# A change to a kernel

A Trainium2 kernel in raw Bass. Each change is traced through the code before it is run; then its result is given, and at the end why.

## The inputs

From the reference program:

~~~python
D_MODEL = 1024
BATCH = 1
SEQ = 256
DEPTH = 2
CHUNK = 64
Q_BLOCK = 128
EPS = 1e-6
FOX_HEAD_DIM = 64
FOX_WIDTH = D_MODEL // 4
FOX_HEADS = FOX_WIDTH // FOX_HEAD_DIM
HGRN_KEY_DIM = 128
HGRN_WIDTH = D_MODEL // 2
HGRN_HEADS = HGRN_WIDTH // 128
HGRN_VAL_DIM = HGRN_WIDTH // HGRN_HEADS
HGRN_FORGET_DIM = HGRN_HEADS * HGRN_KEY_DIM
S5_WIDTH = D_MODEL // 4
S5_GROUP = 16
S5_GROUPS = S5_WIDTH // S5_GROUP
S5_STATE = 64
MIX_WIDTH = FOX_WIDTH + HGRN_WIDTH + S5_WIDTH
D_FF = 2816
IN_SIZES = [FOX_WIDTH, FOX_WIDTH, FOX_WIDTH, FOX_HEADS,
            HGRN_FORGET_DIM, HGRN_FORGET_DIM, HGRN_WIDTH, HGRN_WIDTH,
            S5_WIDTH]
IN_WIDTH = sum(IN_SIZES)
IN_SPLITS = [int(v) for v in np.cumsum(IN_SIZES)[:-1]]
kernel_name = "hybrid_fox_hgrn2_s5_macaron"
~~~

The reference program's inputs, by name, type and shape:

~~~text
x: float32 [1, 256, 1024]
ffn1_norm: float32 [2, 1024]
ffn1_w_gate: float32 [2, 1024, 2816]
ffn1_w_up: float32 [2, 1024, 2816]
ffn1_w_down: float32 [2, 2816, 1024]
mix_norm: float32 [2, 1024]
w_in: float32 [2, 1024, 3076]
fox_f_bias: float32 [2, 4]
fox_q_gain: float32 [2, 64]
fox_k_gain: float32 [2, 64]
hgrn_lb: float32 [2, 512]
hgrn_o_gain: float32 [2, 512]
s5_lambda_re: float32 [2, 16, 64]
s5_lambda_im: float32 [2, 16, 64]
s5_log_step: float32 [2, 16]
s5_B_re: float32 [2, 16, 64, 16]
s5_B_im: float32 [2, 16, 64, 16]
s5_C_re: float32 [2, 16, 16, 64]
s5_C_im: float32 [2, 16, 16, 64]
s5_D: float32 [2, 256]
s5_glu_w: float32 [2, 256, 256]
s5_glu_b: float32 [2, 256]
w_out: float32 [2, 1024, 1024]
ffn2_norm: float32 [2, 1024]
ffn2_w_gate: float32 [2, 1024, 2816]
ffn2_w_up: float32 [2, 1024, 2816]
ffn2_w_down: float32 [2, 2816, 1024]
~~~

## The kernel

This version passes the check below. Parts that the changes do not touch are left out, as marked.

~~~python
from contextlib import ExitStack
import numpy as np
import concourse.bass as bass
from concourse import mybir
F32 = mybir.dt.float32
F32R = mybir.dt.float32r
U8 = mybir.dt.uint8
ALU = mybir.AluOpType
ACT = mybir.ActivationFunctionType
AX = mybir.AxisListType
P = 128
DEPTH = 2
T = 256
D = 1024
KT = D // P
# ... lines 16 to 41 left out
for _name, _n in [("gain_mix", KT), ("gain_ffn2", KT), ("gain_next", KT), ("lam_re", S5_TILES),
                  ("lam_im", S5_TILES), ("log_step", S5_TILES), ("lb_logit", 2 * HEADS), ("later_layer", 1),
                  ("o_gain", HEADS), ("skip", 2), ("glu_b", 2), ("q_gain", 1), ("k_gain", 1), ("f_bias", 1),
                  ("w_forget", KT * FOX_HEADS), ("query_rows", 2), ("key_rows", 2 * FOX_HEADS), ("b_re", 2 * P), ("b_im", 2 * P),
# ... lines 46 to 65 left out
        self.engine, self.sem, self.base, self.per_layer, self.n = engine, sem, layer * per_layer, per_layer, 0
# ... lines 67 to 76 left out
def build(nc, xT, stream, params, gain0, consts, masks, out):
    ctx = ExitStack()
    with ctx:
# ... lines 80 to 84 left out
        x = sb("x", [P, KT, T])
        h_hi = sb("h_hi", [P, KT, T], F32R)
        h_lo = sb("h_lo", [P, KT, T], F32R)
        in_hi = [sb(f"in_hi{s}", [P, 512], F32R) for s in range(QUARTERS)]
        in_lo = [sb(f"in_lo{s}", [P, 512], F32R) for s in range(QUARTERS)]
        forget_w = sb("forget_w", [P, KT * BLK])
# ... lines 91 to 96 left out
        g0 = sb("g0", [P, KT])
# ... lines 98 to 121 left out
        xg = sb("xg", [P, KT, 2, T], F32R, ffn_mem)
# ... lines 123 to 176 left out
        ps = ctx.enter_context(nc.psum_tensor("ps", [P, 8 * 512], F32))
        def bank(b, n=1):
# ... lines 179 to 211 left out
        units_done = sem("units_done")
# ... lines 213 to 226 left out
        x_ready = sem("x_ready")
        acc_done = sem("acc_done")
# ... lines 229 to 237 left out
        out_stored = sem("out_stored")
# ... lines 239 to 279 left out
        cum_ready = sem("cum_ready")
        heads_cleared = sem("heads_cleared")
        sc_done = sem("sc_done")
        sc_read = sem("sc_read")
        max_ready = sem("max_ready")
        exp_done = sem("exp_done")
        p_ready = sem("p_ready")
        pt_done = sem("pt_done")
        pt_act = sem("pt_act")
        pt_dve = sem("pt_dve")
        fo_done = sem("fo_done")
        o_done = sem("o_done")
        osq_ready = sem("osq_ready")
        osum_done = sem("osum_done")
        ones_rounded = sem("ones_rounded")
        osq_hi_ready = sem("osq_hi_ready")
        osq_lo_ready = sem("osq_lo_ready")
        oln = sem("oln")
        orn_ready = sem("orn_ready")
        bg_ready = sem("bg_ready")
        orn_scaled = sem("orn_scaled")
        hgrn_hi_ready = sem("hgrn_hi_ready")
        hgrn_lo_ready = sem("hgrn_lo_ready")
        s5_hi_ready = sem("s5_hi_ready")
        s5_lo_ready = sem("s5_lo_ready")
        fox_hi_ready = sem("fox_hi_ready")
        fox_lo_ready = sem("fox_lo_ready")
        mix_hgrn = sem("mix_hgrn")
        def folded(f, i):
            return 0 < i < ITERS - 1 and (f > 0 or i > 1)
        def folds(f, i):
            return sum(folded(g, j) for g in range(f + 1) for j in range(ITERS if g < f else i + 1))
        block = ctx.enter_context(nc.Block())
        @block.sync
        def _(sp):
            for q in range(QUARTERS):
                for s in range(2):
                    c = slice(q * 512, (q + 1) * 512)
                    sp.dma_start(raw[s][:, c], stream[s, :, c]).then_inc(first_loaded[q], 16)
            def load(n, slot):
                sp.dma_start(raw[slot][:, :], stream[bass.ds(n, 1), :, :].rearrange("o p c -> p (o c)")
                             ).then_inc(raw_loaded[slot], 16)
            def load_split(n, at, slot):
                sp.wait_ge(hi_written, n + 1)
                sp.wait_ge(lo_written, n + 1)
                load(at, slot)
            for l in range(DEPTH):
                def wait_in_split(n):
                    sp.wait_ge(in_lo_written, l * IN_QUARTERS + (n + 1) * QUARTERS)
                load_split(l * SPLIT_UNITS + 2, l * UNITS + 2, 2)
                with sp.Fori(1, ITERS) as i:
                    for p in range(RING):
                        load_split(l * SPLIT_UNITS + i * 3 + p, l * UNITS + i * 3 + p, p)
                for w in range(IN_UNITS):
                    if w < RING:
                        sp.wait_ge(hi_written, l * SPLIT_UNITS + FFN_UNITS + w + 1)
                        sp.wait_ge(lo_written, l * SPLIT_UNITS + FFN_UNITS + w + 1)
                    else:
                        wait_in_split(w - RING)
                    load(l * UNITS + FFN_UNITS + w, w % RING)
                for w in range(OUT_UNITS):
                    if w < RING:
                        wait_in_split(IN_UNITS - RING + w)
                    else:
                        sp.wait_ge(xs_ready, l + 1)
                    load(l * UNITS + FFN_UNITS + IN_UNITS + w, w)
                for p in range(RING):
                    sp.wait_ge(in_lo_written, l * IN_QUARTERS + IN_UNITS * QUARTERS + (10, 12, 14)[p])
                    load(l * UNITS + FFN_UNITS + IN_UNITS + OUT_UNITS + p, p)
                with sp.Fori(1, ITERS) as i:
                    for p in range(RING):
                        load_split(l * SPLIT_UNITS + FFN_UNITS + i * 3 + p,
# ... lines 352 to 358 stand in the diff
        @block.gpsimd
        def _(pool):
            pool.memset(eps[:, :], EPS).then_inc(once, 1)
            pool.memset(tick[:, :], 0.0).then_inc(gu_read, 1)
            pool.memset(cos[:, :, 0:1], 1.0).then_inc(hi_written, RING)
            pool.memset(sin[:, :, 0:1], 0.0).then_inc(lo_written, RING)
            pool.memset(lbs[:, 7, :], 0.0).then_inc(units_done, RING)
            pool.memset(coef[:, 0, :], 0.0).then_inc(in_used, SLOTS)
            pool.memset(lbs[:, 6, :], 0.0).then_inc(raw_loaded[0], 16)
            pool.memset(lbs[:, 5, :], 0.0).then_inc(raw_loaded[1], 16)
            pool.wait_ge(first_loaded[1], 32)
            pool.dma_start(con[:, :], consts).then_inc(consts_loaded, 16)
            pool.dma_start(mask[:, :], masks.rearrange("p j t -> p (j t)")).then_inc(consts_loaded, 16)
            def sum_squares(norm):
                for m in range(1, KT):
                    pool.wait_ge(sq_ready, (norm - 1) * KT + m + 1)
                    if m == 1:
                        pool.wait_ge(sums_done, norm)
                        a = sq[:, 0, :]
                    else:
                        pool.wait_ge(sumsq_added, norm * 7 + m - 1)
                        a = sumsq[:, :]
                    pool.tensor_tensor(sumsq[:, :], a, sq[:, m % 4, :], ALU.add).then_inc(sumsq_added, 1)
            for l in range(DEPTH):
                steps = Steps(pool, pool_step, l, POOL_STEPS)
                row = lambda i: rows[:, i, :]
                flat = [P, 2 * P]
                pool.wait_ge(s5_coef, l + 1)
                n, r = 1, 0
                def squared(r):
                    pc, psn = rot[:, r, 0, :], rot[:, r, 1, :]
                    qc, qs = rot[:, 1 - r, 0, :], rot[:, 1 - r, 1, :]
                    t1 = s5s[:, 11, :]
                    steps.wait()
                    steps.mark(pool.tensor_tensor(qc, pc, pc, ALU.mult))
                    pool.tensor_tensor(t1, psn, psn, ALU.mult)
                    steps.mark(pool.tensor_tensor(qs, pc, psn, ALU.mult))
                    steps.wait()
                    steps.mark(pool.tensor_tensor(qc, qc, t1, ALU.subtract))
                    steps.mark(pool.tensor_tensor(qs, qs, qs, ALU.add))
                squared(0)
                squared(1)
                while n < NC:
                    pc, psn = rot[:, r, 0, :], rot[:, r, 1, :]
                    wide_c = pc.unsqueeze(2).broadcast_to([P, S5_TILES, n])
                    wide_s = psn.unsqueeze(2).broadcast_to([P, S5_TILES, n])
                    tmp = trig_tmp[:, :, 0:n]
                    steps.wait()
                    pool.tensor_tensor(cos[:, :, n:2 * n], cos[:, :, 0:n], wide_c, ALU.mult)
                    pool.tensor_tensor(tmp, sin[:, :, 0:n], wide_s, ALU.mult)
                    steps.mark(pool.tensor_tensor(sin[:, :, n:2 * n], sin[:, :, 0:n], wide_c, ALU.mult))
                    steps.wait()
                    steps.mark(pool.tensor_tensor(cos[:, :, n:2 * n], cos[:, :, n:2 * n], tmp, ALU.subtract))
                    steps.wait()
                    steps.mark(pool.tensor_tensor(tmp, cos[:, :, 0:n], wide_s, ALU.mult))
                    steps.wait()
                    steps.mark(pool.tensor_tensor(sin[:, :, n:2 * n], sin[:, :, n:2 * n], tmp, ALU.add))
                    if 2 * n < NC:
                        squared(r)
                    n, r = 2 * n, 1 - r
                pool.tensor_tensor(ring[:, :, :, 0:1], scalar(0.0, [P, S5_TILES, 2, 1]),
                                   scalar(0.0, [P, S5_TILES, 2, 1]), ALU.add)
                steps.mark(pool.tensor_tensor(ring[:, :, :, 1:], rho[:, 1, :].unsqueeze(2).unsqueeze(3).broadcast_to(
                    [P, S5_TILES, 2, NC - 1]), scalar(1.0, [P, S5_TILES, 2, NC - 1]), ALU.mult))
                cr = prm("c_re").rearrange("p (j c) -> p j c", c=32)
                ci = prm("c_im").rearrange("p (j c) -> p j c", c=32)
                kr = coef[:, 0, :].unsqueeze(2).broadcast_to([P, S5_TILES, 32])
                ki = coef[:, 1, :].unsqueeze(2).broadcast_to([P, S5_TILES, 32])
                minus_ki = coef[:, 2, :].unsqueeze(2).broadcast_to([P, S5_TILES, 32])
                o_re, o_im = c_out[:, 0, :, 0, :], c_out[:, 1, :, 0, :]
                tmp = trig_tmp[:, :, 0:32]
                tmp2 = trig_tmp[:, :, 32:64]
# ... lines 431 to 485 left out
                if l < DEPTH - 1:
                    sum_squares(l * 3 + 3)
        @block.scalar
        def _(e):
# ... lines 490 to 492 left out
            def boundary(norm, hi_at, wait_x, gain):
                for m in range(KT):
# ... lines 495 to 565 left out
            for l in range(DEPTH):
# ... lines 567 to 588 left out
                def split_in(count):
                    for c in (next(quarter) for _ in range(count)):
                        if c < IN_UNITS * QUARTERS:
                            n, part = c // QUARTERS, c % QUARTERS
                            slot = n % RING
                        else:
                            n, part = OUT_PARTS[c - IN_UNITS * QUARTERS]
                            slot = n
                        if slot == RING:
                            e.wait_ge(raw_loaded[slot], (l + 1) * 16)
                        elif c < IN_UNITS * QUARTERS:
                            e.wait_ge(raw_loaded[slot], (l * VISITS + ITERS + n // RING + 1) * 16)
                        else:
                            e.wait_ge(raw_loaded[slot], (l * VISITS + ITERS + IN_UNITS // RING + 1) * 16)
                        e.wait_ge(in_used, l * IN_QUARTERS + c + 1)
                        e.activation(in_hi[c % SLOTS][:, :], raw[slot][:, part * 512:(part + 1) * 512], ACT.Copy
                                     ).then_inc(in_hi_written, 1)
                split_in(4)
                def wait_x1(m):
                    e.wait_ge(x_ready, l * 24 + m + 1)
                boundary(l * 3 + 1, None, wait_x1, prm("gain_mix"))
                split_in(4)
# ... lines 611 to 619 left out
                split_in(4)
                split_in(4)
                split_in(4)
                e.wait_ge(proj_dve, l * 9 + 3)
                e.activation(key[:, :, :], bf[:, :, :], ACT.Sigmoid).then_inc(bf_sig, 1)
                split_in(4)
# ... lines 626 to 631 left out
                split_in(4)
# ... lines 633 to 645 left out
                        e.activation(fsq[:, w, :], bank(6 + w), ACT.Ln, scale=1.0 / FOX_DIM, bias=eps[:, :]
                                     ).then_inc(fln, 1)
                    for w in range(2):
                        e.wait_ge(fln, l * 2 + w + 1)
                        e.activation(fsq[:, w, :], fsq[:, w, :], ACT.Exp, scale=-0.5).then_inc(frn_ready, 1)
                def fox_exp(t):
                    e.wait_ge(max_ready, l * 2 + 2 - t)
                    for hd in range(FOX_HEADS):
                        part = sc[:, hd, 0:P] if t == 0 else sc[:, hd, P:384]
                        e.activation(part, part, ACT.Exp, bias=fst[:, 1, t * 4 + hd:t * 4 + hd + 1],
                                     accum_out=fst[:, 2, t * 4 + hd:t * 4 + hd + 1]).then_inc(exp_done, 1)
                pT_heads = pT.rearrange("p (h c) -> p h c", c=384)
                e.wait_ge(y_ready, l + 1)
                e.activation(z, y, ACT.Gelu_apprx_tanh).then_inc(z_ready, 1)
                split_in(4)
                fox_norm(0)
                e.wait_ge(glu_done, l + 1)
                for m in range(2):
                    last = e.activation(y[:, m, :], bank(7)[:, m * T:(m + 1) * T], ACT.Sigmoid,
                                        bias=prm("glu_b", m, 1))
                last.then_inc(sg_ready, 1)
                split_in(4)
                fox_norm(1)
                split_in(4)
                values(7, lambda t: v_b[:, t, 0:256])
                fox_rms()
                split_in(4)
                values(8, lambda t: v_b[:, t, 256:512])
                split_in(4)
                fox_exp(1)
                e.wait_ge(lev_read, l * NSTEP + len(SMALL) + 1)
                e.wait_ge(attn_cleared, l + 1)
                for g in range(NBLK):
                    blk = slice(g * BLK, (g + 1) * BLK)
                    last = e.activation(attn[blk, :, blk], attn_blk[blk, :, :], ACT.Copy)
                last.then_inc(attn_spread, 1)
                values(9, lambda t: fv[:, t, :])
                e.wait_ge(mix_s5, l + 1)
                e.wait_ge(fqk_ready, l * 2 + 2)
                e.activation(s5_hi[:, :, :], s5_out[:, :, :], ACT.Copy).then_inc(s5_hi_ready, 1)
                fox_exp(0)
                e.wait_ge(pt_done, l * 2 + 1)
                e.activation(pT_heads[:, 0:2, P:384], bank(6).rearrange("p (h c) -> p h c", c=T), ACT.Copy
                             ).then_inc(pt_act, 1)
                e.wait_ge(o_done, l + 1)
                e.activation(osq[:, :], bank(0, 2), ACT.Square).then_inc(osq_ready, 1)
                split_in(4)
                e.wait_ge(pt_done, l * 2 + 2)
                e.activation(pT_heads[:, :, 0:P], bank(6).rearrange("p (h c) -> p h c", c=P), ACT.Copy
                             ).then_inc(pt_act, 1)
                e.wait_ge(osum_done, l + 1)
                e.activation(orn[:, :], bank(2, 2), ACT.Ln, scale=1.0 / P, bias=eps[:, :]).then_inc(oln, 1)
                e.wait_ge(oln, l + 1)
                e.activation(osq[:, :], orn[:, :], ACT.Exp, scale=-0.5).then_inc(orn_ready, 1)
                e.wait_ge(fo_done, l + 1)
                e.activation(fox_hi[:, :, :], bank(4).rearrange("p (a t) -> p a t", a=2), ACT.Copy).then_inc(fox_hi_ready, 1)
                split_in(2)
                e.wait_ge(proj_dve, l * 9 + 9)
                e.activation(bg[:, :, :], bg[:, :, :], ACT.Silu).then_inc(bg_ready, 1)
                split_in(4)
                for hd in range(HEADS):
                    e.wait_ge(mix_hgrn, l * HEADS + hd + 1)
                    e.activation(hgrn_hi[:, hd, :], hgrn_out[:, hd, :], ACT.Copy).then_inc(hgrn_hi_ready, 1)
                split_in(6)
                split_hi(l * SPLIT_UNITS + FFN_UNITS, l * VISITS + 16, 0)
                split_hi(l * SPLIT_UNITS + FFN_UNITS + 1, l * VISITS + 16, 1)
                def wait_x2(m):
                    e.wait_ge(x_ready, l * 24 + 8 + m + 1)
                boundary(l * 3 + 2, l * 2 + 1, wait_x2, prm("gain_ffn2"))
                ffn_start(l * SPLIT_UNITS + FFN_UNITS, l * VISITS + 16, l * 3 + 2, l * 4 + 4)
                ffn_steps(l * 2 + 1, l * SPLIT_UNITS + FFN_UNITS, l * VISITS + 16, l < DEPTH - 1)
                def wait_x3(m):
# ... lines 718 to 723 stand in the diff
                pe.matmul(acc, w_hi, a_hi, start=start, stop=False, skip_group_check=True)
                pe.matmul(acc, w_hi, a_lo, start=False, stop=False, skip_group_check=True)
                return pe.matmul(acc, w_lo, a_hi, start=False, stop=stop, skip_group_check=True)
            def down_acc(m):
                return bank(m // 2)[:, (m % 2) * T:(m % 2 + 1) * T]
            def row_sums(norm, tokens, b):
                pe.wait_ge(consts_loaded, 32)
                pe.wait_ge(sumsq_added, norm * 7 + 7)
                last = pe.matmul(bank(b)[:, 0:T], ones, sumsq[:, :], start=True, stop=True)
                if tokens:
                    for t in range(2):
                        last = pe.matmul(bank(b)[:, T + t:T + t + 1], sumsq[:, t * P:(t + 1) * P], ones[:, 0:1],
                                         start=True, stop=True, skip_group_check=True)
                last.then_inc(sums_done, 1)
            def ffn(f, n0, norm, begin):
                head = f == 0
                for k in range(KT):
                    pe.wait_ge(xg_lo_ready, f * KT + k + 1)
                    if k == 0:
                        pe.wait_ge(lo_written, begin)
                    if k == 6:
                        pe.wait_ge(lo_written, n0 + 2 + RING)
                    elif k % 2 == 0:
                        pe.wait_ge(first_lo, k + 2)
                    if k == 5 and not head:
                        row_sums(norm, False, 3)
                    for m in range(2):
                        for s in range(2):
                            w = k * 256 + m * P
                            last = three(bank(4 + m)[:, s * T:(s + 1) * T], hi[s][:, w:w + P], lo[s][:, w:w + P],
                                         xg_hi[:, k, :], xg_lo[:, k, :], k == 0 and s == 0, k == KT - 1)
                last.then_inc(units_done, 2)
                def gate_up(half, n, slot, wide, between=lambda: None):
                    pe.wait_ge(lo_written, n + 1 + RING)
                    for m in range(2):
                        if m == 1:
                            between()
                        for k in range(KT):
                            w = k * 256 + m * P
                            if not wide:
                                last = three(bank(6 + m)[:, half * T:(half + 1) * T], hi[slot][:, w:w + P],
                                             lo[slot][:, w:w + P], xg_hi[:, k, :], xg_lo[:, k, :],
                                             k == 0, k == KT - 1)
                                continue
                            b = 6 - 2 * half + m
                            pe.matmul(bank(b), hi[slot][:, w:w + P], xg[:, k, :, :].rearrange("p s t -> p (s t)"),
                                      start=k == 0, stop=False, skip_group_check=True)
                            last = pe.matmul(bank(b)[:, 0:T], lo[slot][:, w:w + P], xg_hi[:, k, :],
                                             start=False, stop=k == KT - 1, skip_group_check=True)
                    last.then_inc(units_done, 1)
                def step(i, g, first=False, wide=True):
                    n = n0 + i * 3 + 2
                    pe.wait_ge(gu_read, f * ITERS + i + (1 if first else 2))
                    gate_up(0, n, 2, wide, lambda: row_sums(norm, False, 3) if head and first else None)
                    if first and wide:
                        pe.wait_ge(gu_read, f * ITERS + i + 2)
                    gate_up(1, n + 1, 0, wide)
                    pe.wait_ge(lo_written, n + 3 + RING)
                    pe.wait_ge(act_lo_ready, f * ITERS + i + 1)
                    for m in range(KT):
                        for k in range(2):
                            w = k * D + m * P
                            last = three(down_acc(m), hi[1][:, w:w + P], lo[1][:, w:w + P],
                                         act_hi[1 - g][:, k, :], act_lo[1 - g][:, k, :],
                                         first and m % 2 == 0 and k == 0, False)
                    last.then_inc(units_done, 1)
                step(0, 1, True, folded(f, 1))
                with pe.Fori(0, (ITERS - 3) // 2) as ii:
                    step(ii * 2 + 1, 0)
                    step(ii * 2 + 2, 1)
                step(ITERS - 2, 0, wide=False)
                pe.wait_ge(lo_written, n0 + FFN_UNITS + RING)
                pe.wait_ge(act_lo_ready, f * ITERS + ITERS)
                for m in range(KT):
                    for k in range(2):
# ... lines 799 to 805 stand in the diff
            for _ in range(18):
                pe.matmul(bank(0), zero[:, 0:P], zero[:, :], start=True, stop=True, skip_group_check=True)
            for l in range(DEPTH):
                ffn(l * 2, l * SPLIT_UNITS, l * 3, l * (SPLIT_UNITS + 2) + RING)
                dve_units = [0, 1, 2, 3, 4, 5, 6, 10, 11]
                def quarter_ready(n, part):
                    pe.wait_ge(in_lo_written, l * IN_QUARTERS + n * QUARTERS + part + 1)
                def unit_ready(n):
                    if n - 2 in dve_units:
                        pe.wait_ge(proj_dve, l * 9 + dve_units.index(n - 2) + 1)
                    elif n >= 2:
                        pe.wait_ge(proj_act, l * 6 + (n - 2 - 7) * 2 + 2)
                def project(n, at_tile={}):
                    unit_ready(n)
                    b = bank(4 + n % 2)
                    for k in range(KT):
                        part, w = k // 2, k % 2 * 256
                        w_hi, w_lo = in_hi[(n * QUARTERS + part) % SLOTS], in_lo[(n * QUARTERS + part) % SLOTS]
                        if k in at_tile:
                            at_tile[k]()
                        if k % 2 == 0:
                            quarter_ready(n, part)
                        if n == 0:
                            pe.wait_ge(h_lo_ready, l * KT + k + 1)
                        for m in range(2):
                            last = three(b[:, m * T:(m + 1) * T], w_hi[:, w + m * P:w + m * P + P],
                                         w_lo[:, w + m * P:w + m * P + P], h_hi[:, k, :], h_lo[:, k, :],
                                         k == 0 and m == 0, k == KT - 1)
                        if k % 2 == 1:
                            last.then_inc(in_used, 1)
                def project_tokens(n, at_tile={}):
                    unit_ready(n)
                    b = bank(4 + n % 2)
                    for k in range(KT):
                        part, w = k // 2, k % 2 * 256
                        w_hi, w_lo = in_hi[(n * QUARTERS + part) % SLOTS], in_lo[(n * QUARTERS + part) % SLOTS]
                        if k in at_tile:
                            at_tile[k]()
                        if k % 2 == 0:
                            quarter_ready(n, part)
                        for t in range(2):
                            tok = slice(t * P, (t + 1) * P)
                            last = three(b[:, t * 256:(t + 1) * 256], h_hi[:, k, tok], h_lo[:, k, tok],
                                         w_hi[:, w:w + 256], w_lo[:, w:w + 256],
                                         k == 0 and t == 0, k == KT - 1)
                        if k % 2 == 1:
                            last.then_inc(in_used, 1)
                def s5_input():
                    pe.wait_ge(proj_dve, l * 9 + 1)
                    pe.wait_ge(tables_ready, l * 2 + 2)
                    for i in range(LAG):
                        for part, name in enumerate(("b_re", "b_im")):
                            for h in range(2):
                                for q in range(4):
                                    r = slice(32 * q, 32 * q + 32)
                                    w = (prm(name, h * P, P) if i == LAG - 1 else
                                         w_lag[:, i, part, h * P:(h + 1) * P])
                                    at = h * 256 + part * NC
                                    last = pe.matmul(bank(q)[:, at:at + NC], w[r, :],
                                                     u[r, h, i * NC:(i + 1) * NC],
                                                     start=i == 0 and part == 0 and h == 0, stop=i == LAG - 1,
                                                     skip_group_check=True)
                    last.then_inc(bu_done, 1)
                def lag_matrix():
                    pe.wait_ge(tables_ready, l * 2 + 1)
                    for h in range(2):
                        for part, name in enumerate(("bt_re", "bt_im")):
                            for q in range(4):
                                jj = q * 2 + h
                                last = pe.matmul(bank(6)[32 * q:32 * q + 32, h * 96:(h + 1) * 96],
                                                 prm(name, jj * 32, 32), c_out[:, part, jj, 0:3, :],
                                                 start=h == 0 and part == 0, stop=part == 1, skip_group_check=True)
# ... lines 878 to 1012 left out
                def forget():
                    pe.wait_ge(forget_ready, l + 1)
                    for k in range(KT):
                        g = k % NBLK
                        last = pe.matmul(bank(7)[g * BLK:(g + 1) * BLK, 0:T], forget_w[:, k * BLK:(k + 1) * BLK], x[:, k, :],
                                         start=k < NBLK, stop=k >= KT - NBLK, skip_group_check=True)
# ... lines 1019 to 1069 left out
        def _(v):
# ... lines 1071 to 1076 left out
            def rest_of_x(f, m, gain):
                if f is None:
                    v.wait_ge(h_hi_ready, l * KT + m + 1)
# ... lines 1080 to 1082 left out
                v.wait_ge(xg_hi_ready, f * KT + m + 1)
                v.scalar_tensor_tensor(xg_lo[:, m, :], x[:, m, :], gain[:, m:m + 1], xg_hi[:, m, :].bitcast(F32),
                                       ALU.mult, ALU.subtract).then_inc(xg_lo_ready, 1)
            def boundary(wait_acc, scale, f, gain, acc=acc, more=True):
                for m in range(KT):
                    wait_acc(m)
                    v.scalar_tensor_tensor(x[:, m, :], acc(m), scale, x[:, m, :], ALU.mult, ALU.add
                                           ).then_inc(x_ready, 1)
                    if m >= 1 and more:
                        rest_of_x(f, m - 1, gain)
                if more:
                    rest_of_x(f, KT - 1, gain)
# ... lines 1095 to 1166 left out
            for l in range(DEPTH):
# ... lines 1168 to 1232 left out
                def bounds():
# ... lines 1234 to 1249 left out
                    v.tensor_tensor(gate_columns(forget_w), by_tile(prm("w_forget")),
                                    prm("gain_mix").unsqueeze(2).broadcast_to([P, KT, FOX_HEADS]), ALU.mult
                                    ).then_inc(forget_ready, 1)
                ffn_steps(l * 2, l * SPLIT_UNITS, l * 3, False, {2: angles, 3: coefficients, 5: bounds})
                def wait_ffn1(m):
                    if m < KT - 2:
# ... lines 1256 to 1259 left out
                def split_in(count):
                    for c in (next(quarter) for _ in range(count)):
                        if c < IN_UNITS * QUARTERS:
                            slot, part = c // QUARTERS % RING, c % QUARTERS
                        else:
                            slot, part = OUT_PARTS[c - IN_UNITS * QUARTERS]
                        v.wait_ge(in_hi_written, l * IN_QUARTERS + c + 1)
                        v.tensor_tensor(in_lo[c % SLOTS][:, :], raw[slot][:, part * 512:(part + 1) * 512],
                                        in_hi[c % SLOTS][:, :].bitcast(F32), ALU.subtract
                                        ).then_inc(in_lo_written, 1)
                split_in(4)
# ... lines 1271 to 1355 left out
                split_in(4)
                v.wait_ge(rstd_ready, l * 3 + 2)
                take_lags()
                split_in(4)
                take(1, bf[:, 0:2, :])
                split_in(4)
                s5_scan()
                take(2, bf[:, 2:4, :])
                split_in(4)
# ... lines 1365 to 1370 left out
                split_in(4)
# ... lines 1372 to 1387 left out
                split_in(4)
# ... lines 1389 to 1399 left out
                st.wait()
                st.mark(v.tensor_tensor_scan(fl[:, 2, :], ones[0:GATES, 0:1].broadcast_to([GATES, T]), fl[:, 0, :], 0.0,
                                             ALU.mult, ALU.add))
                st.mark(v.tensor_scalar(fst[:, 0, 0:1], prm("q_gain"), FOX_DIM ** -0.5, None, ALU.mult))
                st.wait()
                cum = fl[:, 2, :]
                v.wait_ge(heads_cleared, l + 1)
                for odd in range(2):
                    r = slice(0, 2 * FOX_HEADS) if odd else slice(64, GATES)
                    v.tensor_scalar(fqk[r, 0, odd:FOX_HEADS:2, :], cum[r, :].unsqueeze(1).broadcast_to([2 * FOX_HEADS, 2, T]),
                                    prm("query_rows", 0, 1)[r, :], prm("query_rows", 1, 1)[r, :], ALU.mult, ALU.add)
                    for hd in (odd, odd + 2):
                        last = v.tensor_scalar(fqk[r, 1, hd, :], cum[r, :], prm("key_rows", 2 * hd, 1)[r, :],
                                               prm("key_rows", 2 * hd + 1, 1)[r, :], ALU.mult, ALU.add)
                last.then_inc(cum_ready, 1)
                take(5, plain[:, 0, :, :])
                split_in(4)
                scores(0)
                extend(1)
                scores(1)
                take(6, plain[:, 1, :, :])
                split_in(4)
                v.wait_ge(sg_ready, l + 1)
                by_lag = lambda t: t.rearrange("p m (i c) -> p m i c", i=LAG)
                for m in range(2):
                    last = v.tensor_tensor(s5_out[:, m, :].rearrange("p (c i) -> p i c", i=LAG), by_lag(z)[:, m, :, :],
                                           by_lag(y)[:, m, :, :], ALU.mult)
                last.then_inc(mix_s5, 1)
                extend(2)
                scores(2)
                extend(3)
                scores(3)
                split_in(4)
                extend(4)
                scores(4)
                extend(5)
                def normalize(w):
                    v.wait_ge(frn_ready, l * 2 + w + 1)
                    gain = fst[:, 0, 0:1] if w == 0 else prm("k_gain")
                    for odd in range(2):
                        r = slice(64 * odd, 64 * odd + 64)
                        last = v.scalar_tensor_tensor(fqk[r, w, odd:FOX_HEADS:2, :], plain[r, w, :, :], gain[r, :],
                                                      fsq[r, w, :].rearrange("p (a t) -> p a t", a=2),
                                                      ALU.mult, ALU.mult)
                    last.then_inc(fqk_ready, 1)
                normalize(0)
                normalize(1)
                scores(5)
                extend(6)
                split_in(4)
                scores(6)
                def fox_mask(t):
                    v.wait_ge(sc_done, l * 2 + 2 - t)
                    at, n = t * P, (t + 1) * P
                    for odd in range(2):
                        last = v.tensor_tensor(sc[:, odd:4:2, at:at + n],
                                               bank(6 + odd)[:, 0:2 * n].rearrange("p (h s) -> p h s", h=2),
                                               cmask[:, 2 * P - n:].unsqueeze(1).broadcast_to([P, 2, n]), ALU.add)
                    last.then_inc(sc_read, 1)
                    v.wait_ge(sc_read, l * 2 + 2 - t)
                    st.mark(v.tensor_reduce(fst[:, 0, t * 4:t * 4 + 4], sc[:, :, at:at + n], AX.X, ALU.max))
                    st.wait()
                    v.tensor_scalar(fst[:, 1, t * 4:t * 4 + 4], fst[:, 0, t * 4:t * 4 + 4], -1.0, None, ALU.mult
                                    ).then_inc(max_ready, 1)
                def fox_probabilities(t):
                    v.wait_ge(exp_done, l * 8 + 8 - 4 * t)
                    at, n = t * P, (t + 1) * P
                    st.mark(v.reciprocal(fst[:, 3, t * 4:t * 4 + 4], fst[:, 2, t * 4:t * 4 + 4]))
                    st.wait()
                    v.tensor_tensor(sc[:, :, at:at + n], sc[:, :, at:at + n],
                                    fst[:, 3, t * 4:t * 4 + 4].unsqueeze(2).broadcast_to([P, 4, n]), ALU.mult
                                    ).then_inc(p_ready, 1)
# ... lines 1472 to 1484 stand in the diff
                              bank(7).rearrange("p (h c) -> p h c", c=T)).then_inc(pt_dve, 1)
                fox_probabilities(0)
                v.wait_ge(osq_ready, l + 1)
                v.tensor_copy(osq_hi, osq[:, :]).then_inc(osq_hi_ready, 1)
                v.wait_ge(osq_hi_ready, l + 1)
                v.tensor_tensor(osq_lo, osq[:, :], osq_hi.bitcast(F32), ALU.subtract).then_inc(osq_lo_ready, 1)
                split_in(4)
                take(11, bg[:, 2:4, :])
                v.wait_ge(fox_hi_ready, l + 1)
                v.tensor_tensor(fox_lo[:, :, :], bank(4).rearrange("p (a t) -> p a t", a=2), fox_hi[:, :, :].bitcast(F32), ALU.subtract
                                ).then_inc(fox_lo_ready, 1)
                v.wait_ge(orn_ready, l + 1)
                v.tensor_tensor(orn[:, :], bank(0, 2), osq[:, :], ALU.mult).then_inc(orn_scaled, 1)
                split_in(2)
                v.wait_ge(bg_ready, l + 1)
                v.wait_ge(orn_scaled, l + 1)
                for hd in range(HEADS):
                    last = v.scalar_tensor_tensor(hgrn_out[:, hd, :], orn[:, hd * T:(hd + 1) * T], prm("o_gain", hd, 1),
                                                  bg[:, hd, :], ALU.mult, ALU.mult)
                    last.then_inc(mix_hgrn, 1)
                split_in(4)
                for hd in range(HEADS):
                    v.wait_ge(hgrn_hi_ready, l * HEADS + hd + 1)
                    v.tensor_tensor(hgrn_lo[:, hd, :], hgrn_out[:, hd, :], hgrn_hi[:, hd, :].bitcast(F32), ALU.subtract
                                    ).then_inc(hgrn_lo_ready, 1)
                split_in(6)
                st.close()
                split_lo(l * SPLIT_UNITS + FFN_UNITS, 0)
                split_lo(l * SPLIT_UNITS + FFN_UNITS + 1, 1)
                def wait_out(m):
                    if m % 2 == 0:
                        v.wait_ge(in_used, l * IN_QUARTERS + IN_UNITS * QUARTERS + SLOTS + (10, 12, 14, 16)[m // 2])
                boundary(wait_out, 1.0, l * 2 + 1, prm("gain_ffn2"),
# ... lines 1518 to 1524 stand in the diff
                boundary(wait_ffn2, 0.5, l * 2 + 2, prm("gain_next"), more=l < DEPTH - 1)
def _tiles(w, cols):
    k = w.shape[0] // P
    return w.reshape(k, P, cols // 256, 256).transpose(2, 1, 0, 3).reshape(cols // 256, P, k * 256)
def _unit_stream(inputs, l):
    def ffn(name):
        g = _tiles(inputs[name + "_w_gate"][l], FF)
        u = _tiles(inputs[name + "_w_up"][l], FF)
        d = inputs[name + "_w_down"][l].reshape(ITERS, 2, P, D).transpose(0, 2, 1, 3).reshape(ITERS, P, 2 * D)
        order = [g[0], u[0]]
        for i in range(1, ITERS):
            order += [g[i], u[i], d[i - 1]]
        return order + [d[ITERS - 1]]
    w = inputs["w_in"][l]
    a = FOX_HEADS * FOX_DIM
    b = 3 * a + FOX_HEADS
    parts = {"q": w[:, 0:a], "k": w[:, a:2 * a], "v": w[:, 2 * a:3 * a], "bq": w[:, b:b + 512],
             "bf": w[:, b + 512:b + 1024], "bi": w[:, b + 1024:b + 1536], "bg": w[:, b + 1536:b + 2048],
             "u": w[:, b + 2048:b + 2304]}
    cols = np.concatenate([parts[n] for n in ("u", "bf", "bq", "q", "k", "bi", "v", "bg")], axis=1)
    w_in = list(_tiles(cols, IN_UNITS * 256))
    w_out = list(_tiles(inputs["w_out"][l], D))
    return ffn("ffn1") + w_in + w_out + ffn("ffn2")
def _params(inputs, l):
    par = np.zeros((P, NPAR), np.float32)
    def put(name, a):
        at, n = COLS[name]
        par[:a.shape[0], at:at + n] = a
    def cols(v):
        return v.reshape(-1, P).T
    place = [4 * (n % 2) + n // 2 for n in range(S5_TILES)]
    def states(v):
        return cols(v)[:, place]
    def by_row(v):
        return np.repeat(v.reshape(2, 4, 1, P), 32, axis=2).reshape(2, P, P).transpose(1, 0, 2).reshape(P, 2 * P)
    put("gain_mix", cols(inputs["mix_norm"][l]))
    put("gain_ffn2", cols(inputs["ffn2_norm"][l]))
    put("gain_next", cols(inputs["ffn1_norm"][(l + 1) % DEPTH]))
    put("lam_re", states(inputs["s5_lambda_re"][l].reshape(-1)))
    put("lam_im", states(inputs["s5_lambda_im"][l].reshape(-1)))
    put("log_step", states(np.repeat(inputs["s5_log_step"][l], STATE)))
    put("row_re", by_row(inputs["s5_lambda_re"][l].reshape(-1)))
    put("row_im", by_row(inputs["s5_lambda_im"][l].reshape(-1)))
    put("row_step", by_row(np.repeat(inputs["s5_log_step"][l], STATE)))
    put("lb_logit", np.concatenate([cols(inputs["hgrn_lb"][d]) for d in range(DEPTH)], axis=1))
    put("later_layer", np.full((P, 1), 1.0 if l else 0.0, np.float32))
    put("o_gain", cols(inputs["hgrn_o_gain"][l]))
    put("skip", cols(inputs["s5_D"][l]))
    put("glu_b", cols(inputs["s5_glu_b"][l]))
    put("q_gain", np.tile(inputs["fox_q_gain"][l], 2)[:, None])
    put("k_gain", np.tile(inputs["fox_k_gain"][l], 2)[:, None])
    rows = np.r_[0:2 * FOX_HEADS, 64:GATES]
    bias, query, key = np.zeros((GATES, 1)), np.zeros((GATES, 2)), np.zeros((GATES, FOX_HEADS, 2))
    bias[rows, 0] = np.tile(inputs["fox_f_bias"][l], 4)
    for r in (0, 64):
        query[r:r + FOX_HEADS, 0] = query[r + FOX_HEADS:r + 2 * FOX_HEADS, 1] = 1.0
        for hd in range(FOX_HEADS):
            key[r + hd, hd, 1], key[r + FOX_HEADS + hd, hd, 0] = 1.0, -1.0
    put("f_bias", bias)
    put("query_rows", query)
    put("key_rows", key.reshape(GATES, -1))
    forget = inputs["w_in"][l][:, 3 * 256:3 * 256 + FOX_HEADS]
    put("w_forget", forget.reshape(KT, P, FOX_HEADS).transpose(1, 0, 2).reshape(P, -1))
    put("glu_w", inputs["s5_glu_w"][l].reshape(2, P, 256).transpose(1, 0, 2).reshape(P, -1))
    for name, src in (("b_re", "s5_B_re"), ("b_im", "s5_B_im")):
        w = inputs[src][l]
        a = np.zeros((P, 2, P), np.float32)
        for g in range(GROUPS):
            r, c = (g * GROUP) % P, (g % 2) * STATE
            a[r:r + GROUP, g // 8, c:c + STATE] = w[g].T
        put(name, a.reshape(P, -1))
# ... lines 1596 to 1618 left out
def kernel(**inputs):
# ... lines 1620 to 1623 left out
    arrays = {
        "xT": np.ascontiguousarray(inputs["x"][0].T.reshape(KT, P, T).transpose(1, 0, 2)),
        "stream": np.stack([u for l in range(DEPTH) for u in _unit_stream(inputs, l)]),
        "params": np.stack([_params(inputs, l) for l in range(DEPTH)]),
# ... lines 1628 to 1633 left out
    out = nc.dram_tensor("out", (P, KT, T), F32, kind="ExternalOutput").ap()
# ... lines 1635 to 1637 left out
~~~

## The check

Each version is built for the chip and then run in the instruction-level simulator with its race detector on. The run must end, and the outputs must be finite and agree with the reference within bounds. A version can fail by a data race, a semaphore race, a deadlock, NaN or inf, wrong values, a read of memory that it has not written, or a refusal by the build. The simulator fills memory that was never written with NaN and refuses most reads of bytes that still belong to an earlier tile. The race detector takes semaphore waits and drains, with what follows from them, as order. Queue order serves between TensorE's matmuls and transposes, except in the row-tile case below; on another engine it does not order a compute instruction's write after an earlier compute instruction's read, whatever the distance. It also counts as data races, when nothing orders them, two engines on one PSUM bank and 32-partition quadrant, reads included; two matmuls from different row tiles of one tiling mode into one bank and quadrant; and two Pool instructions in which different Q7 cores both read or both write the same 16 partitions, the cores being counted from each operand's start partition. A wait on an engine's compute instruction covers its earlier compute instructions. Most reads of SBUF or PSUM bytes last written under another tensor's name are refused, padding included.

## Change 1, to the kernel above

~~~diff
--- before.py
+++ after.py
@@ -352,7 +352,7 @@
                                    l * UNITS + FFN_UNITS + IN_UNITS + OUT_UNITS + i * 3 + p, p)
                 for p in range(AHEAD if l < DEPTH - 1 else 0):
                     load_split((l + 1) * SPLIT_UNITS + p, (l + 1) * UNITS + p, p)
-            for m in range(KT):
+            for m in range(0, KT, 2):
                 sp.wait_ge(x_ready, 24 * (DEPTH - 1) + 16 + m + 1)
                 sp.dma_start(out[:, m, :], x[:, m, :]).then_inc(out_stored, 16)
             sp.wait_ge(out_stored, 16 * KT)
@@ -718,6 +718,9 @@
                     e.wait_ge(x_ready, l * 24 + 16 + m + 1)
                 if l < DEPTH - 1:
                     boundary(l * 3 + 3, l * 2 + 2, wait_x3, prm("gain_next"))
+            for m in range(1, KT, 2):
+                e.wait_ge(x_ready, 24 * (DEPTH - 1) + 16 + m + 1)
+                e.dma_start(out[:, m, :], x[:, m, :]).then_inc(out_stored, 16)
         @block.tensor
         def _(pe):
             def three(acc, w_hi, w_lo, a_hi, a_lo, start, stop):
@@ -799,7 +802,7 @@
                         w = k * D + m * P
                         last = three(down_acc(m), hi[2][:, w:w + P], lo[2][:, w:w + P],
                                      act_hi[0][:, k, :], act_lo[0][:, k, :], False, k == 1)
-                    if m % 2 == 1 and m < KT - 1:
+                    if m % 2 == 1 and m < KT - 1 or f == 2 * DEPTH - 1 and m == KT - 2:
                         last.then_inc(acc_done, 1)
                 last.then_inc(units_done, 1)
             pe.wait_ge(zeros_set, 1)
@@ -1472,13 +1475,13 @@
                 fox_mask(1)
                 extend(7)
                 scores(7)
-                split_in(4)
                 fox_probabilities(1)
+                fox_mask(0)
                 scores(8)
+                split_in(4)
                 v.wait_ge(s5_hi_ready, l + 1)
                 v.tensor_tensor(s5_lo[:, :, :], s5_out[:, :, :],
                                 s5_hi[:, :, :].bitcast(F32), ALU.subtract).then_inc(s5_lo_ready, 1)
-                fox_mask(0)
                 take(10, bg[:, 0:2, :])
                 v.wait_ge(pt_done, l * 2 + 1)
                 v.tensor_copy(pT.rearrange("p (h c) -> p h c", c=384)[:, 2:4, P:384],
@@ -1518,7 +1521,7 @@
                          lambda m: out_bank(m // 2)[:, (m % 2) * T:(m % 2 + 1) * T])
                 ffn_steps(l * 2 + 1, l * SPLIT_UNITS + FFN_UNITS, l * 3 + 2, l < DEPTH - 1)
                 def wait_ffn2(m):
-                    if m < KT - 2:
+                    if m < KT - 2 or l == DEPTH - 1 and m == KT - 2:
                         v.wait_ge(acc_done, l * 6 + 3 + m // 2 + 1)
                     else:
                         v.wait_ge(units_done, l * SPLIT_UNITS + 2 * FFN_UNITS + RING)
~~~

### Trace

1. The hunks, in order.
- Hunk 1: SyncE stores only even `m` of `x` to `out`; `x_ready`, `out_stored`.
- Hunk 2: ScalarE stores odd `m` after its layer loop; same semaphores.
- Hunk 3: TensorE adds one `acc_done` increment for `f == 3`, `m == 6`; `down_acc`, banks 0 to 3.
- Hunk 4: VectorE moves `fox_mask(0)` up behind `fox_probabilities(1)`, and one `split_in(4)` down behind `scores(8)`; `sc`, `fst`, banks 6 and 7, `sc_done`, `in_lo_written`.
- Hunk 5: `wait_ffn2` for `l == 1`, `m == 6` waits on `acc_done` instead of `units_done`; bank 3.

2. Hunks 1 and 2. `boundary` on VectorE increments `x_ready` once per `m`, 24 per layer. The last boundary gives values 41 to 48. SyncE waits for 41, 43, 45, 47 and ScalarE for 42, 44, 46, 48, each `24 + 16 + m + 1`, so each store follows the write of `x[:, m, :]`. Eight DMAs of 16 give 128, and `sp.wait_ge(out_stored, 16 * KT)` asks for the full 128, which only all eight can meet. The Trainium skill, "DMA: Bandwidth & Descriptors", states that a plain DMA from ACT is HWDGE like one from SP. The `out` slices are disjoint. Closed.

3. Hunk 3, the count. The condition parses as `(m % 2 == 1 and m < 7) or (f == 3 and m == 6)`. Each `ffn` increments at `m` = 1, 3, 5: `f` = 0 gives 1 to 3, `f` = 1 gives 4 to 6, `f` = 2 gives 7 to 9, `f` = 3 gives 10, 11, 12. The new increment, on the last matmul of `m == 6`, gives 13. That matmul carried no increment before; `units_done` sits on the last matmul of `m == 7`. No earlier wait value shifts.

4. Hunk 5, the count. For `l = 1` the wait is `6 + 3 + m // 2 + 1`: `m` = 0, 1 wait 10; 2, 3 wait 11; 4, 5 wait 12; `m = 6` waits 13; `m = 7` still waits on `units_done`. Value 13 is reachable, by one increment only. For `l = 0` nothing changes.

5. Hunks 3 and 5, the bank. `down_acc(m)` is `bank(m // 2)[:, (m % 2) * T:(m % 2 + 1) * T]`. With `T = 256`, `m = 6` is bank 3, columns 0 to 255, and `m = 7` is bank 3, columns 256 to 511. After 13 is posted, TensorE issues the six matmuls of `m = 7` (two `k`, three each) with no wait between them and those of `m = 6`. VectorE, released by 13, runs `v.scalar_tensor_tensor(x[:, m, :], acc(m), scale, x[:, m, :], ...)`. The definition of VectorE's default `acc` is left out; the pairing `m // 2` in `wait_ffn2` matches the printed `down_acc`.

6. Does anything order that read against the `m = 7` writes? VectorE's wait on 13 covers matmuls up to `m = 6` only. TensorE's last waits are `lo_written` and `act_lo_ready`, both before the `m` loop, so it never waits for the read. For `m` = 0, 2, 4 the increment comes after the odd partner, so the bank is finished; for `m = 6` it now comes half way. The Trainium skill, "PSUM — Partial Sum Buffer", states that two engines on one bank and quadrant collide even at disjoint columns. Both accesses span 128 partitions. The check counts this pair as a data race, and no semaphore path joins them on any schedule.

7. Hunk 4, buffers. `fox_probabilities(1)` works on `sc[:, :, 128:384]` and `fst` columns 4 to 7. `fox_mask(0)` writes `sc[..., 0:128]`, `fst[:, 0, 0:4]` and `fst[:, 1, 0:4]`: disjoint from its new neighbour. `fst[:, 0, 0:1]` is read as `gain` in `normalize(0)`. Its overwrite follows `v.wait_ge(sc_done, l * 2 + 2)`; the TensorE lines linking `fqk_ready` to `sc_done` are left out. Banks 6 and 7 are read behind that same wait, and `max_ready` still counts `t = 1` then `t = 0`.

8. Hunk 4, liveness. Can `sc_done` at `l * 2 + 2` depend on the delayed `split_in(4)` through `quarter_ready`, or on `scores(8)`? That depends on where TensorE places the `t = 0` scores, in lines left out. ScalarE's fourth-quarter `split_in(4)` precedes `fox_exp(1)` and waits on nothing VectorE delayed in the printed lines. `p_ready` is still posted before the new wait. The number of `split_in` calls and `st` marks is unchanged. No cycle shows in the printed lines.

9. Weighing. Hunks 1 and 2 close on `x_ready` and the full count 128, and the counts of hunks 3 and 5 agree. A deadlock from hunk 4 would come earlier, in layer 0, but it is only possible and rests on unseen lines. The bank 3 conflict in the last boundary is unordered on every schedule. The forecast is a data race between VectorE's read of `acc(6)` and TensorE's writes of `down_acc(7)`.

Verdict before the run: it fails with a data race (chance of passing: 4 in 100).

### Result

The version failed with a data race.

~~~text
PsumBankConflict: PSUM bank conflict (core 0): DVE READ(ps) and the earlier PE WRITE(ps) both use PSUM bank 3, partitions 0-31, and nothing orders them: the earlier instruction is PE instruction #7618 and engine DVE is only synchronized with PE instructions through #7612.
Prior Instruction I-7881 :  PE Matmult out=[dt.float32@ps_set+1792:[[4096, 128], [1, 256]]] in=[dt.float32r@act_hi0_set+256:[[512, 128], [1, 256]], dt.float32r@lo2_set+1920:[[2048, 128], [1, 128]]] start_tensor_calc=False stop_tensor_calc=True tile_size=(128, 128) tile_position=(0, 0)  update:S[units_done]++1
Current Instruction I-9765 : DVE TensorScalarPtr wait:S[acc_done]>=13 out=[dt.float32@x_set+1536:[[2048, 128], [1, 256]]] in=[dt.float32@ps_set+1536:[[4096, 128], [1, 256]], 0.5, dt.float32@x_set+1536:[[2048, 128], [1, 256]]] op0=AluOpType.mult reverse0=False op1=AluOpType.add reverse1=False apply_transpose=False is_tensor_scalar_addr=False is_scalar_tensor_tensor=True is_tensor_tensor_scan=False negate_second_output=False  update:S[x_ready]++1
~~~

## Trying a fix

Steps 5 and 6 found it: `acc_done>=13` covers PE through #7612, while #7618, the sixth matmul of `m == 7`, writes `ps_set+1792` beside the read at `ps_set+1536`, both bank 3. The read must follow `units_done`; hunks 3 and 5 are the fault, as no other bank shows free.

~~~diff
--- before.py
+++ after.py
@@ -803,5 +803,5 @@
                         last = three(down_acc(m), hi[2][:, w:w + P], lo[2][:, w:w + P],
                                      act_hi[0][:, k, :], act_lo[0][:, k, :], False, k == 1)
-                    if m % 2 == 1 and m < KT - 1 or f == 2 * DEPTH - 1 and m == KT - 2:
+                    if m % 2 == 1 and m < KT - 1:
                         last.then_inc(acc_done, 1)
                 last.then_inc(units_done, 1)
@@ -1522,5 +1522,5 @@
                 ffn_steps(l * 2 + 1, l * SPLIT_UNITS + FFN_UNITS, l * 3 + 2, l < DEPTH - 1)
                 def wait_ffn2(m):
-                    if m < KT - 2 or l == DEPTH - 1 and m == KT - 2:
+                    if m < KT - 2:
                         v.wait_ge(acc_done, l * 6 + 3 + m // 2 + 1)
                     else:
~~~

With `m = 6` waiting on `units_done`, which the last matmul of `m == 7` increments, bank 3 is finished before VectorE reads it. `acc_done` again ends at 12, its highest awaited value. The split stores and the moved `fox_mask(0)` stay. The run had already reached the last boundary, so a deadlock in the mixing part is unlikely; wrong values or a fault in the stores could still show, though their counts close at 128. Chance of passing: 93 in 100.

The patched version passed the check.

The pass confirms that restoring both conditions removes the conflict; the patched version was not run on a chip. The patch cures the fault and gives up the early read of `m = 6`. "The read must follow `units_done`" is too strong: TensorE could instead wait for VectorE's read of `m = 6` before it issues the matmuls of `m = 7`. That order was not tried. The split stores and hunk 4 passed only together, so neither is proven alone.

## Why change 1 failed

The deciding rule is in the Trainium skill, "PSUM — Partial Sum Buffer", and in the check: two engines on one bank and quadrant collide, even at disjoint columns. Before the change the wait on `units_done`, incremented by the last matmul of `m = 7`, protected this read, since matmuls complete in program order. On a chip, by that page, an overlap raises `PSUM_COLLISION` and the reader mostly gets wrong data.

The trace in hindsight. Steps 5 and 6 decided it, and they hold. Step 5 rested on the left-out definition of `acc`; the message confirms the bank. Steps 7 and 8 rested on left-out TensorE lines. The patched version differs from the failing one only in the two conditions, so it keeps the moved `fox_mask(0)`, the delayed `split_in(4)` and the split stores. The deadlock doubt and the `fst[:, 0, 0:1]` doubt are therefore settled for the simulator; on a chip they are not run.

To carry over. When a change signals a PSUM reader earlier, map each accumulator index to its bank and check that the increment sits on the last matmul into that bank and quadrant, not only the last one into the columns being read, or that every later matmul into them is made to wait for the read.
